# A change to a kernel

A Trainium2 kernel in raw Bass. Each change is traced through the code before it is run; then its result is given, and at the end why.

## The inputs

From the reference program:

~~~python
D_MODEL = 1024
BATCH = 1
SEQ = 256
DEPTH = 1
DEC_BATCH = 8
DEC_SEQ = 4
PAST_LEN = 256
PAGE_SIZE = 128
HEAD_DIM = 64
H_A = 8
HKV_A = 1
G_A = H_A // HKV_A
H_IDX = 8
D_IDX = 64
TOPK_A_MAX = 256
H_B = 8
HKV_B = 2
G_B = H_B // HKV_B
MOBA_BLOCK = 256
TOPK_B = 3
D_FF = 2752
ROPE_THETA = 10000.0
EPS = 1e-6
Q_BLOCK = 128
W_QA = H_A * HEAD_DIM
W_KA = HKV_A * HEAD_DIM
W_VA = HKV_A * HEAD_DIM
W_QI = H_IDX * D_IDX
W_KI = D_IDX
W_WI = H_IDX
W_QB = H_B * HEAD_DIM
W_KB = HKV_B * HEAD_DIM
W_VB = HKV_B * HEAD_DIM
N_IN = W_QA + W_KA + W_VA + W_QI + W_KI + W_WI + W_QB + W_KB + W_VB + 2 * D_MODEL
kernel_name = "hybrid_dsa_moba_macaron_step"
_drawn_inputs = setup_inputs
def setup_inputs(seed: int = 0) -> dict:
    key = jax.random.key(seed)
    ks = jax.random.split(key, 32)
    n_pages = PAST_LEN // PAGE_SIZE
    n_used = DEC_BATCH * n_pages
    n_pool = n_used + n_used // 4
    def nrm(k, shape, scale=1.0):
        return jax.random.normal(k, shape, jnp.float32) * scale
    def gain(k, shape):
        return 1.0 + 0.01 * jax.random.normal(k, shape, jnp.float32)
    page_table = jax.random.permutation(ks[7], n_pool)[:n_used].reshape(DEC_BATCH, n_pages).astype(jnp.int32)
    return {
        "x_prompt": nrm(ks[0], (BATCH, SEQ, D_MODEL)),
        "x_sample": nrm(ks[1], (DEC_BATCH, DEC_SEQ, D_MODEL)),
        "cache_k_a": nrm(ks[2], (DEPTH, n_pool, PAGE_SIZE, HKV_A, HEAD_DIM)),
        "cache_v_a": nrm(ks[3], (DEPTH, n_pool, PAGE_SIZE, HKV_A, HEAD_DIM)),
        "cache_kidx_a": nrm(ks[4], (DEPTH, n_pool, PAGE_SIZE, D_IDX)),
        "cache_k_b": nrm(ks[5], (DEPTH, n_pool, PAGE_SIZE, HKV_B, HEAD_DIM)),
        "cache_v_b": nrm(ks[6], (DEPTH, n_pool, PAGE_SIZE, HKV_B, HEAD_DIM)),
        "page_table": page_table,
        "ffn1_norm": gain(ks[8], (DEPTH, D_MODEL)),
        "ffn1_w_in": nrm(ks[9], (DEPTH, D_MODEL, 2 * D_FF), D_MODEL ** -0.5),
        "ffn1_w_out": nrm(ks[10], (DEPTH, D_FF, D_MODEL), D_FF ** -0.5),
        "mix_norm": gain(ks[11], (DEPTH, D_MODEL)),
        "w_in": nrm(ks[12], (DEPTH, D_MODEL, N_IN), D_MODEL ** -0.5),
        "q_norm_a": gain(ks[13], (DEPTH, HEAD_DIM)),
        "k_norm_a": gain(ks[14], (DEPTH, HEAD_DIM)),
        "q_norm_b": gain(ks[15], (DEPTH, HEAD_DIM)),
        "k_norm_b": gain(ks[16], (DEPTH, HEAD_DIM)),
        "gate_bias": nrm(ks[17], (DEPTH, 2 * D_MODEL), 0.01),
        "w_up_a": nrm(ks[18], (DEPTH, H_A * HEAD_DIM, D_MODEL), (H_A * HEAD_DIM) ** -0.5),
        "w_up_b": nrm(ks[19], (DEPTH, H_B * HEAD_DIM, D_MODEL), (H_B * HEAD_DIM) ** -0.5),
        "w_out": nrm(ks[20], (DEPTH, D_MODEL, D_MODEL), D_MODEL ** -0.5),
        "ffn2_norm": gain(ks[21], (DEPTH, D_MODEL)),
        "ffn2_w_in": nrm(ks[22], (DEPTH, D_MODEL, 2 * D_FF), D_MODEL ** -0.5),
        "ffn2_w_out": nrm(ks[23], (DEPTH, D_FF, D_MODEL), D_FF ** -0.5),
    }
def setup_inputs(seed=0):
    import zlib
    import numpy as np
    out = dict(_drawn_inputs(seed))
    spreads = {}
    factors = {'ffn1_norm': 7.722,
     'mix_norm': 4.898,
     'q_norm_a': 52.953,
     'k_norm_a': 32.371,
     'q_norm_b': 56.998,
     'k_norm_b': 22.032,
     'gate_bias': 64.0,
     'ffn2_norm': 42.088}
    for name, (base, spread) in spreads.items():
        noise = np.random.default_rng([zlib.crc32(name.encode()), seed]).standard_normal(out[name].shape)
        drawn = base * np.exp(spread * noise) if base else spread * noise
        out[name] = __import__('jax').numpy.asarray(drawn.astype(out[name].dtype))
    for name, factor in factors.items():
        out[name] = (out[name] * factor).astype(out[name].dtype)
    return out
~~~

## The kernel

This version passes the check below. Parts that the changes do not touch are left out, as marked.

~~~python
from contextlib import ExitStack
import numpy as np
import concourse.bass as bass
from concourse import mybir
F32 = mybir.dt.float32
F32R = mybir.dt.float32r
BF16 = mybir.dt.bfloat16
I32 = mybir.dt.int32
ALU = mybir.AluOpType
ACT = mybir.ActivationFunctionType
AX = mybir.AxisListType.X
P = 128
EPS = 1e-6
ROPE_THETA = 10000.0
NEG = -float(2.0 ** 100)
TAKEN = -3.0e38
TAKEN_LIMIT = -2.0e38
NP_TOK, N_SEQ, N_NEW = 256, 8, 4
NS_TOK = N_SEQ * N_NEW
N = NP_TOK + NS_TOK
PAST = 256
PAGE = 128
NPG = PAST // PAGE
HD = 64
HEADS = 8
TOPK_PROMPT = NP_TOK // 4
TOPK_SAMPLE = (PAST + N_NEW) // 4
NK_S = PAST + NS_TOK
D = 1024
KB = D // P
DFF = 2752
FB = -(-DFF // P)
FTAIL = DFF - (FB - 1) * P
TC = 256
NR, NU = 3, 4
AHEAD = NU
C_ID, C_SWAP, C_BLK, C_ONE = 0, P, 2 * P, 3 * P
C_COS, C_SIN = 4 * P, 4 * P + N
C_CAUSAL = C_SIN + N
C_MASKS = C_CAUSAL + 2 * P
C_EXP = C_MASKS + NK_S
C_EXPT = C_EXP + 2 * P
C_HSEL = C_EXPT + 2 * NS_TOK
C_ALL = C_HSEL + HEADS
def shape_constants():
# ... lines 46 to 48 left out
    pos = np.concatenate([np.arange(NP_TOK), np.tile(PAST + np.arange(N_NEW), N_SEQ)]).astype(np.float32)
    ang = (pos[None, :] * inv[:, None]).astype(np.float32)
    c[:, C_COS:C_COS + N] = np.tile(np.cos(ang), (4, 1))
    c[:, C_SIN:C_SIN + N] = np.tile(np.concatenate([-np.sin(ang), np.sin(ang)]), (2, 1))
# ... lines 53 to 93 left out
    def one(*cols):
        tiles.append([(0, P, 0, KB, a, w, "w_in", 0, s) for a, w, s in cols])
    ffn(1)
    first["P"] = len(tiles), len(units)
# ... lines 98 to 136 left out
U_QI, U_KA, U_KI, U_KB, U_VB, U_VW, U_QB, U_QA, U_GATE, U_END = 0, 4, 5, 6, 7, 8, 9, 13, 17, 33
NORMED = [U_KA, U_KB] + list(range(U_QB, U_QA + 4))
LAST_QUERY = {U_KB: 0, U_QB + 3: 1, U_QA + 3: 2}
ROTATED = [u for u in range(U_GATE) if u not in (U_VB, U_VW)]
GAIN_OF = {U_KA: 41, U_KB: 43} | {u: 42 for u in range(U_QB, U_QB + 4)} | {u: 40 for u in range(U_QA, U_QA + 4)}
GAIN_ROWS = 44
IDX, MOBA, DSA = 0, 1, 2
N_STEPS = 24
STEPS_OF_SLOT = {12 + i: [2 * i, 2 * i + 1] for i in range(4)} | {u: [u - 9] for u in range(17, U_END)}
KEY_SLOTS = {u: (2 * u - 2, 2 * u - 1) for u in range(1, 7)}
TOK_SLOT = 11
ROT_DELAY = 3
CHORE_SLOT, CHORES_PER_SLOT = 18, 3
def step_kind(m):
    kind, a = divmod(m, 8)
    return (kind, 1, a) if a < 4 else (kind, 0, a - 4) if a < 6 else (kind, 2, a - 6)
def step_heads(form, i):
    return (i // 2, [2 * (i % 2), 2 * (i % 2) + 1], 2 * P) if form == 1 else (i, [0, 1, 2, 3], P)
def out_group(m):
    kind, form, i = step_kind(m)
    g = (kind - 1) * 3 + {1: 0, 0: 1, 2: 2}[form]
    return g, i == {1: 3, 0: 1, 2: 1}[form]
def build(nc, a, o):
# ... lines 160 to 168 left out
    with ctx:
        sems = {}
        def sem(name):
            sems[name] = ctx.enter_context(nc.semaphore(name))
            return sems[name]
        here = [-(-nc.sbuf_base // 128) * 128]
        def sb(name, shape, dt=F32, at=None):
            size = int(np.prod(shape[1:])) * (2 if dt == BF16 else 4)
            where = here[0] if at is None else at
            t = nc.alloc_sbuf_tensor_at(name, shape, dt, offset=where)
            if at is None:
                here[0] += -(-size // 32) * 32
            return t, where
        def new(name, shape, dt=F32):
            return sb(name, shape, dt)[0]
# ... lines 184 to 198 left out
        ahi, _ = sb("ahi", [P, 4, N], F32R, at=blk(4))
        alo, _ = sb("alo", [P, 4, N], F32R, at=blk(16))
        gates, _ = sb("gates", [P, 16, N], at=blk(20))
# ... lines 202 to 206 left out
        ytok, _ = sb("ytok", [P, 3, D], at=at_kt)
        mhi, _ = sb("mhi", [P, KB, N], F32R, at=blk(36))
        mlo, _ = sb("mlo", [P, KB, N], F32R, at=at_kt)
        va_pg = new("va_pg", [P, N_SEQ * NPG, HD])
        vb_pg = new("vb_pg", [P, N_SEQ * NPG, P])
# ... lines 212 to 238 left out
        sel_s = new("sel_s", [NS_TOK, NK_S], BF16)
        nmax = new("nmax", [P, 4 * N_STEPS])
        rsum = new("rsum", [P, 4 * N_STEPS])
        rinv = new("rinv", [P, 4 * N_STEPS])
        wi_p = new("wi_p", [P, 2, HEADS])
        wsel = new("wsel", [P, 2, HEADS])
        wcol = new("wcol", [P, 2])
        wexp = new("wexp", [P, 2, NS_TOK])
        assert here[0] <= nc.sbuf_usable_end and end_kraw <= nc.sbuf_usable_end, (here, end_kraw, nc.sbuf_usable_end)
        ps = [ctx.enter_context(nc.psum_tensor(f"ps{i}", [P, 512], F32)) for i in range(8)]
        zloc = ([qi[:, i, :] for i in range(4)] + [kv[:, i, :] for i in range(5)]
                + [qb[:, i, :] for i in range(4)] + [qa[:, i, :] for i in range(4)])
        KT_OF = {IDX: 0, MOBA: 1, DSA: 2}
        Q_OF = {IDX: qi, MOBA: qb, DSA: qa}
        K_OF = {IDX: kv[:, 1, :], MOBA: kv[:, 2, :], DSA: kv[:, 0, :]}
        c_ = lambda at, n, rows_=P: cst[0:rows_, at:at + n]
        raw_in = [sem(f"raw_in{i}") for i in range(NR)]
        up_b_done, gated, x_rest_in = sem("up_b_done"), sem("gated"), sem("x_rest_in")
        (const_in, consts_in, x_in, rows_in, ptab_in, pages_in, out_done, gains_T, gains_ready, scaled_gains, masks_ready,
         xT_done, x_ready, squares_ready, ms_done, root_ready, rstd_ready, scaled, n_hi, n_lo,
         w_hi, w_lo, unit_done, gate_scaled, up_scaled, silu_done, pair_free, prod_ready, h_hi, h_lo, down_evac, keysT_done, keysT_act, keysT_dve,
         z_ready, zsq_ready, zg_ready, zms_done, zroot_ready, zrstd_ready, zn_ready, swapped, rot_ready, rot_cos, z_final, tok_T, tok_ready, wexp_ps, wexp_ready,
         qz_ready, qz_zero, logits_done, max_done, soft_done, idx_acc, score_ps, score_ready, sel_ready, rinv_ready,
         probs_ready, probsT_done, probsT_ready, pv_done, out_hi, out_lo, va2_ready, sig_ready, m_scaled, m_hi, m_lo,
         o_evac, yT_done, y_ready, dve_chain, act_chain, pool_chain, wi_ready) = [sem(s) for s in (
             "const_in consts_in x_in rows_in ptab_in pages_in out_done gains_T gains_ready scaled_gains masks_ready "
             "xT_done x_ready squares_ready ms_done root_ready rstd_ready scaled n_hi n_lo "
             "w_hi w_lo unit_done gate_scaled up_scaled silu_done pair_free prod_ready h_hi h_lo down_evac keysT_done keysT_act keysT_dve "
             "z_ready zsq_ready zg_ready zms_done zroot_ready zrstd_ready zn_ready swapped rot_ready rot_cos z_final tok_T tok_ready wexp_ps wexp_ready "
             "qz_ready qz_zero logits_done max_done soft_done idx_acc score_ps score_ready sel_ready rinv_ready "
             "probs_ready probsT_done probsT_ready pv_done out_hi out_lo va2_ready sig_ready m_scaled m_hi m_lo "
             "o_evac yT_done y_ready dve_chain act_chain pool_chain wi_ready").split()]
        LOOP_TILES, LOOP_UNITS, LOOP_PAIRS = 6, 12, 6
        G_LOOPS = FB // 2 // 3
        G_HEAD = 2
        D_LOOPS = D // TC // 2
        FIRST_SPLITS = {1: (0,), 5: (1,), 8: (2, 3)}
        MS_AFTER = (2, 1)
        MS_BANK = (7, 0, 7)
        BANKS_FREE = 3
        DOWN_FREE = 3
        UP_B_BANK = (7, 6, 2, 3)
        KEYS_BANK = (3, 0)
        def landed_per_turn(n):
            return landed[n + LOOP_TILES] - landed[n]
        def keys_of(g):
            return kt[:, g // 4, :, :].rearrange("p b k -> p (b k)")[:, (g % 4) * 512:(g % 4 + 1) * 512]
        def index_among(u, those):
            return those.index(u)
        def sample_columns(ap, kind, s):
            order = "p (b s m t) -> p s m b t" if kind == MOBA else "p (b m s t) -> p s m b t"
            return ap.rearrange(order, b=N_SEQ, m=4, s=2, t=N_NEW)[:, s]
        def z_bank(u):
            return (6, 7, 1, 2)[u] if u < 4 else 6 + u % 2
        def last_of_bank(u):
            return u - 2 if u >= 6 else u - 4
        def out_views(t, bank, kind, form):
            if form < 2:
                return [(t[:, :, form * P:(form + 1) * P], bank[:, :].rearrange("p (m q) -> p m q", m=4))]
            halves = [slice(s * HD, (s + 1) * HD) for s in range(2)]
            return [(t[h, :, NP_TOK:N].rearrange("p m (b t) -> p m b t", t=N_NEW),
                     sample_columns(bank[h, 0:2 * P], kind, s)) for s, h in enumerate(halves)]
        block = ctx.enter_context(nc.Block())
        @block.sync
        def _(sp):
# ... lines 304 to 318 left out
            sp.dma_start(xtok[0:NS_TOK, 2, :], a["x_sample"].rearrange("b t d -> (b t) d")).then_inc(x_in, 16)
            for cols, x_part_in in ((slice(0, D // 2), x_in), (slice(D // 2, D), x_rest_in)):
                sp.dma_start(xtok[:, 0:2, cols], a["x_prompt"].rearrange("b (t p) d -> p (b t) d", p=P)[:, :, cols])\
                    .then_inc(x_part_in, 16)
# ... lines 323 to 345 left out
        def _(pool):
            pool_ops = [0]
            def squares(r, ready, base):
                n = pool_ops[0]
                for k in range(KB + 1):
                    if k < KB:
# ... lines 352 to 354 left out
                        dst = sq_block[k % 2] if k else ssq
                        nc.gpsimd.tensor_tensor(dst, x[:, k, :], x[:, k, :], ALU.mult).then_inc(pool_chain, 1)
                    if k >= 2:
                        pool.wait_ge(pool_chain, n + 2 * k - 2)
# ... lines 359 to 380 left out
            def sample_queries(kind):
                if kind == IDX:
                    pool.wait_ge(keysT_done, 12)
                    nc.gpsimd.memset(qz[:], 0.0).then_inc(qz_zero, 1)
                    pool.wait_ge(qz_zero, 1)
                for s in range(2):
                    half = slice(s * HD, (s + 1) * HD)
                    dst = sample_columns(qz[half, kind, :], kind, s)
                    src = Q_OF[kind][half, :, NP_TOK:N].rearrange("p m (b t) -> p m b t", t=N_NEW)
                    nc.gpsimd.tensor_copy(dst, src).then_inc(qz_ready, 1)
                    pool.wait_ge(qz_ready, 2 * kind + s + 1)
            def weigh(m):
                kind, form, i = step_kind(m)
                nh, w = {1: (2, 2 * P), 0: (4, P), 2: (1, NK_S)}[form]
                pool.wait_ge(rinv_ready, m - 7)
                pool.wait_ge(soft_done, m + 1)
                pv = probs[:, m % 2, 0:nh * w].rearrange("p (h k) -> p h k", h=nh)
                r = rinv[:, 4 * m:4 * m + nh].unsqueeze(2).to_broadcast([P, nh, w])
                nc.gpsimd.tensor_tensor(pv, pv, r, ALU.mult).then_inc(probs_ready, 1)
            for u in range(U_END):
                if u - 1 != NORMED[-1]:
# ... lines 402 to 404 left out
                if u - ROT_DELAY in ROTATED:
                    i = index_among(u - ROT_DELAY, ROTATED)
                    z = zloc[u - ROT_DELAY]
                    pool.wait_ge(swapped, i + 1)
                    nc.gpsimd.tensor_tensor(z, z, c_(C_COS, N), ALU.mult).then_inc(rot_cos, 1)
                    pool.wait_ge(rot_cos, i + 1)
                    pool.wait_ge(rot_ready, i + 1)
                    nc.gpsimd.tensor_tensor(z, z, rot_tmp[:, i % 2, :], ALU.add).then_inc(z_final, 1)
                    if u - ROT_DELAY in LAST_QUERY:
                        pool.wait_ge(z_final, i + 1)
# ... lines 415 to 418 left out
                if u - 1 in NORMED:
                    i = index_among(u - 1, NORMED)
                    pool.wait_ge(zg_ready, i + 1)
                    pool.wait_ge(zrstd_ready, i + 1)
                    nc.gpsimd.tensor_tensor(zloc[u - 1], zloc[u - 1], roots[:, i % 2, :], ALU.mult).then_inc(zn_ready, 1)
                if u == TOK_SLOT:
                    pool.wait_ge(tok_ready, 3)
# ... lines 426 to 430 left out
        def _(act):
            act.dma_start(cst[:, 0:P], a["constants"][:, 0:P]).then_inc(const_in, 16)
            act.dma_start(rows[:], a["gain_rows"]).then_inc(rows_in, 16)
            def split_hi(v, it=0):
                n, c0, w, nk = units[v]
                step = 0 if isinstance(it, int) else landed_per_turn(n)
                act.wait_ge(raw_in[n % NR], landed[n] + step * it)
                if v >= NU:
                    act.wait_ge(unit_done, v - NU + 1 + LOOP_UNITS * it)
                nc.scalar.activation(whi[:, v % NU, 0:nk, 0:w], raw[:, n % NR, 0:nk, c0:c0 + w], ACT.Copy)\
                    .then_inc(w_hi, 1)
            preloads = [0]
            def preload(function):
                c = 5 + preloads[0]
                preloads[0] += 1
                nc.scalar.activation(eps_col[:, c:c + 1], eps_col[:, 0:1], function)
            def root(r):
                act.wait_ge(ms_done, r + 1)
                nc.scalar.activation(rms, ps[MS_BANK[r]][:, 0:N], ACT.Sqrt, bias=eps_col[:, 0:1]).then_inc(root_ready, 1)
            def norm_hi(r, k, it=0):
                act.wait_ge(scaled, KB * r + k + 1 + 4 * it)
                at = slice(k, k + 1) if isinstance(it, int) else bass.ds(4 * it + k, 1)
                nc.scalar.activation(nhi[:, at, :], tmp[:, k % 2, :, :], ACT.Copy).then_inc(n_hi, 1)
# ... lines 454 to 482 left out
            def gate_up(f):
                for p in range(G_HEAD):
                    pair(f, p)
                with act.Fori(0, G_LOOPS) as it:
                    for p in range(G_HEAD, G_HEAD + LOOP_PAIRS):
                        pair(f, p, it)
                for p in range(G_HEAD + G_LOOPS * LOOP_PAIRS, FB):
                    pair(f, p)
            def down_turn(it):
                v0 = first["D1"][1]
                for j in range(LOOP_UNITS):
                    if j % 6 >= 4:
                        norm_hi(1, 2 * (j // 6) + j % 6 - 4, it)
                    split_hi(v0 + j + AHEAD, it)
# ... lines 497 to 499 left out
            vp = first["P"][1]
            def attend(m):
                if 8 <= m - 2 < N_STEPS:
                    n = m - 2 - 8
                    act.wait_ge(probsT_done, n + 1)
                    if n >= 2:
                        act.wait_ge(pv_done, n - 1)
                    if step_kind(m - 2)[1] == 2:
                        nc.scalar.activation(probsT[:, n % 2, 0:256], ps[2 + n % 2][:, 0:256], ACT.Copy)
                        nc.scalar.activation(probsT[0:NS_TOK, n % 2, 256:384], ps[2 + n % 2][0:NS_TOK, 256:384],
                                             ACT.Copy).then_inc(probsT_ready, 1)
                    else:
                        nc.scalar.activation(probsT[:, n % 2, :], ps[2 + n % 2][:, :], ACT.Copy).then_inc(probsT_ready, 1)
                if m < N_STEPS:
                    kind, form, i = step_kind(m)
                    nh, w = {1: (2, 2 * P), 0: (4, P), 2: (1, NK_S)}[form]
                    if m >= 2:
                        k2, f2, i2 = step_kind(m - 2)
                        if k2 != IDX:
                            act.wait_ge(probsT_done, m - 2 - 8 + 1)
                        elif f2 != 2:
                            act.wait_ge(idx_acc, m - 2 + 1)
                        else:
                            act.wait_ge(score_ps, i2 + 1)
                    act.wait_ge(logits_done, m + 1)
                    if kind == IDX:
                        nc.scalar.activation(probs[:, m % 2, 0:nh * w], ps[m % 2][:, 0:nh * w], ACT.Relu).then_inc(soft_done, 1)
                    else:
                        act.wait_ge(max_done, m - 7)
                        for h in range(nh):
                            ins = nc.scalar.activation(probs[:, m % 2, h * w:(h + 1) * w], ps[m % 2][:, h * w:(h + 1) * w],
                                                       ACT.Exp, bias=nmax[:, 4 * m + h:4 * m + h + 1],
                                                       accum_out=rsum[:, 4 * m + h:4 * m + h + 1])
                        ins.then_inc(soft_done, 1)
            def outputs_hi(m):
                if 8 <= m - 2 < N_STEPS and out_group(m - 2)[1]:
                    g = out_group(m - 2)[0]
                    kind, form, _ = step_kind(m - 2)
                    act.wait_ge(pv_done, m - 2 - 8 + 1)
                    dst_t = bhi if kind == MOBA else ahi
                    for dst, src in out_views(dst_t, ps[5 - g % 2], kind, form):
                        ins = nc.scalar.activation(dst, src, ACT.Copy)
                    ins.then_inc(out_hi, 1)
            for u in range(U_END):
                last_root = u - 1 == NORMED[-1]
                for m in STEPS_OF_SLOT.get(u, []):
                    if not last_root:
                        attend(m)
                if u == TOK_SLOT:
                    for t in range(3):
# ... lines 550 to 557 left out
                for m in STEPS_OF_SLOT.get(u, []):
                    outputs_hi(m)
                if u == 0:
                    preload(ACT.Sqrt)
# ... lines 562 to 570 left out
                if u in NORMED:
                    i = index_among(u, NORMED)
                    z = zloc[u]
                    act.wait_ge(z_ready, u + 1)
                    if i >= 2:
                        act.wait_ge(zms_done, i - 1)
                    nc.scalar.activation(act_tmp[:, i % 2, 0, :], z, ACT.Square).then_inc(zsq_ready, 1)
                    act.wait_ge(zsq_ready, i + 1)
                    nc.scalar.activation(z, z, ACT.Copy, scale=gains[:, GAIN_OF[u]:GAIN_OF[u] + 1]).then_inc(zg_ready, 1)
                for g in KEY_SLOTS.get(u, ())[0:1]:
                    act.wait_ge(keysT_done, g + 1)
                    nc.scalar.activation(keys_of(g), ps[KEYS_BANK[0]][:, :], ACT.Copy).then_inc(keysT_act, 1)
                if last_root:
                    for m in STEPS_OF_SLOT.get(u, []):
                        attend(m)
            for m in (N_STEPS, N_STEPS + 1):
                attend(m)
                outputs_hi(m)
            preload(ACT.Sigmoid)
            vu = first["U"][1]
            act.wait_ge(z_ready, U_END)
            def gate(j):
                for b in (j, 8 + j):
                    nc.scalar.activation(gates[:, b, :], gates[:, b, :], ACT.Sigmoid,
                                         bias=gains[:, 24 + b:25 + b]).then_inc(sig_ready, 1)
            gate(0)
            for j in range(8):
                if j < 7:
                    gate(j + 1)
                split_hi(vu + j + AHEAD)
                act.wait_ge(m_scaled, j + 1)
                nc.scalar.activation(mhi[:, j, :], tmp[:, j % 2, 0, :], ACT.Copy).then_inc(m_hi, 1)
            vo = first["O"][1]
            for j in range(8):
                split_hi(vo + j + AHEAD)
                norm_hi(2, j)
            gate_up(2)
            vd = first["D2"][1]
            for j in range(2 * LOOP_UNITS):
                if vd + j + AHEAD < len(units):
                    split_hi(vd + j + AHEAD)
        @block.vector
        def _(dve):
            chained = [0]
            def link(ins):
                chained[0] += 1
                ins.then_inc(dve_chain, 1)
                dve.wait_ge(dve_chain, chained[0])
            def split_lo(v, it=0):
                n, c0, w, nk = units[v]
                dve.wait_ge(w_hi, v + 1 + LOOP_UNITS * it)
                nc.vector.tensor_tensor(wlo[:, v % NU, 0:nk, 0:w], raw[:, n % NR, 0:nk, c0:c0 + w],
                                        whi[:, v % NU, 0:nk, 0:w].bitcast(F32), ALU.subtract).then_inc(w_lo, 1)
# ... lines 624 to 629 left out
            for c in (40, 42):
                nc.vector.tensor_scalar(gains[:, c:c + 1], gains[:, c:c + 1], HD ** -0.5, None, ALU.mult).then_inc(scaled_gains, 1)
            def scale(r, k, ready, base, it=0):
                dve.wait_ge(ready, base + k + 1 + 4 * it)
                if isinstance(it, int):
                    at, g = slice(k, k + 1), slice(8 * r + k, 8 * r + k + 1)
                    if k >= 2:
                        dve.wait_ge(n_lo, KB * r + k - 1)
                else:
                    at, g = bass.ds(4 * it + k, 1), bass.ds(4 * it + 8 * r + k, 1)
                    dve.wait_ge(n_lo, KB * r + k - 1 + 4 * it)
                nc.vector.tensor_scalar(tmp[:, k % 2, :, :], x[:, at, :], gains[:, g], None, ALU.mult).then_inc(scaled, 1)
            def norm_lo(r, k, it=0):
                dve.wait_ge(n_hi, KB * r + k + 1 + 4 * it)
                at = slice(k, k + 1) if isinstance(it, int) else bass.ds(4 * it + k, 1)
                nc.vector.tensor_tensor(nlo[:, at, :], tmp[:, k % 2, :, :], nhi[:, at, :].bitcast(F32),
                                        ALU.subtract).then_inc(n_lo, 1)
            def inverse_rms(r):
                dve.wait_ge(root_ready, r + 1)
                link(nc.vector.reciprocal(rstd[:], rms))
            for k in range(KB + 1):
                if k < KB:
                    scale(0, k, x_ready, 0)
                if k:
                    norm_lo(0, k - 1)
                for v in FIRST_SPLITS.get(k, ()):
                    split_lo(v)
            dve.wait_ge(consts_in, 16)
            nc.vector.tensor_copy(idb[:], c_(C_ID, P)).then_inc(masks_ready, 1)
            nc.vector.tensor_copy(causalb[:], c_(C_CAUSAL, 2 * P)).then_inc(masks_ready, 1)
            def pair(f, p, it=0):
# ... lines 661 to 668 left out
                nc.vector.tensor_tensor(act_tmp[0:w, p % 2, 0, :], ps[2 * (p % 3)][0:w, 0:N], rstd[0:w, :],
                                        ALU.mult).then_inc(gate_scaled, 1)
                if gp >= 2:
                    dve.wait_ge(h_lo, gp - 1 + LOOP_PAIRS * it)
                nc.vector.tensor_tensor(tmp[0:w, p % 2, 0, :], ps[2 * (p % 3) + 1][0:w, 0:N], rstd[0:w, :],
                                        ALU.mult).then_inc(pair_free, 1)
                if p:
                    split_lo(v - 1 + AHEAD, it)
                dve.wait_ge(silu_done, gp + 1 + LOOP_PAIRS * it)
                dve.wait_ge(pair_free, gp + 1 + BANKS_FREE + LOOP_PAIRS * it)
                nc.vector.tensor_tensor(tmp[0:w, p % 2, 0, :], act_tmp[0:w, p % 2, 0, :], tmp[0:w, p % 2, 0, :],
                                        ALU.mult).then_inc(prod_ready, 1)
                if p:
                    split_lo(v + AHEAD, it)
# ... lines 683 to 686 left out
            def gate_up(f):
                for p in range(G_HEAD):
                    pair(f, p)
                with dve.Fori(0, G_LOOPS) as it:
                    for p in range(G_HEAD, G_HEAD + LOOP_PAIRS):
                        pair(f, p, it)
                for p in range(G_HEAD + G_LOOPS * LOOP_PAIRS, FB):
                    pair(f, p)
# ... lines 695 to 724 left out
            def top_k(work, rounds, final, mask, kind_final):
                r = work.shape[0]
                def one_round(n):
                    link(nc.vector.max(best[0:r, :], work[:]))
                    if n == rounds - 1 and kind_final:
                        link(nc.vector.memset(best[0:r, kind_final:8], TAKEN))
                    link(nc.vector.match_replace(work[:], best[0:r, :], work[:], TAKEN))
                def finish():
                    link(nc.vector.tensor_scalar(work[:], work[:], TAKEN_LIMIT, NEG, ALU.is_gt, ALU.mult))
                    nc.vector.tensor_tensor(final[:], work[:], mask, ALU.add).then_inc(sel_ready, 1)
                return [lambda n=n: one_round(n) for n in range(rounds)] + [finish]
            chores = (top_k(acc1, TOPK_PROMPT // 8, sel1, c_(C_CAUSAL, 2 * P), 0)
                      + top_k(acc0, TOPK_PROMPT // 8, sel0, c_(C_CAUSAL + P, P), 0)
                      + top_k(acc_s, -(-TOPK_SAMPLE // 8), sel_s, c_(C_MASKS, NK_S, NS_TOK), TOPK_SAMPLE % 8))
            def attend(m):
                if 8 <= m < N_STEPS:
                    kind, form, i = step_kind(m)
                    nh, w = {1: (2, 2 * P), 0: (4, P), 2: (1, NK_S)}[form]
                    dve.wait_ge(logits_done, m + 1)
                    nc.vector.tensor_reduce(nmax[:, 4 * m:4 * m + nh], ps[m % 2][:, 0:nh * w].rearrange("p (h k) -> p h k", h=nh),
                                            AX, ALU.max, negate=True).then_inc(max_done, 1)
                if m == 8:
                    dve.wait_ge(score_ps, 2)
                    nc.vector.tensor_tensor(acc_s[:], ps[3][0:NS_TOK, 0:NK_S], c_(C_MASKS, NK_S, NS_TOK), ALU.add)\
                        .then_inc(score_ready, 1)
                    dve.wait_ge(score_ready, 1)
            def attend_late(m):
# ... lines 752 to 767 left out
                if 8 <= m < N_STEPS:
                    nh = {1: 2, 0: 4, 2: 1}[step_kind(m)[1]]
                    dve.wait_ge(soft_done, m + 1)
                    nc.vector.reciprocal(rinv[:, 4 * m:4 * m + nh], rsum[:, 4 * m:4 * m + nh]).then_inc(rinv_ready, 1)
            def outputs_lo(m):
                if 8 <= m - 2 < N_STEPS and out_group(m - 2)[1]:
                    g = out_group(m - 2)[0]
                    kind, form, _ = step_kind(m - 2)
                    dve.wait_ge(out_hi, g + 1)
                    lo_t, hi_t = (blo, bhi) if kind == MOBA else (alo, ahi)
                    for (dst, src), (hi, _) in zip(out_views(lo_t, ps[5 - g % 2], kind, form),
                                                   out_views(hi_t, ps[5 - g % 2], kind, form)):
                        ins = nc.vector.tensor_tensor(dst, src, hi.bitcast(F32), ALU.subtract)
                    ins.then_inc(out_lo, 1)
            for u in range(U_END):
                for m in STEPS_OF_SLOT.get(u, []):
                    attend(m)
                if u >= CHORE_SLOT:
                    for _ in range(CHORES_PER_SLOT):
# ... lines 787 to 796 left out
                bank = ps[z_bank(u)]
                if u < U_GATE:
                    w = units[vp + u][2]
                    nc.vector.tensor_tensor(zloc[u][0:w], bank[0:w, 0:N], rstd[0:w, :], ALU.mult).then_inc(z_ready, 1)
                else:
                    nc.vector.tensor_tensor(gates[:, u - U_GATE, :], bank[:, 0:N], rstd[:], ALU.mult).then_inc(z_ready, 1)
                if u:
                    split_lo(vp + u + AHEAD)
                for m in STEPS_OF_SLOT.get(u, []):
                    outputs_lo(m)
                if u - ROT_DELAY in ROTATED:
                    i = index_among(u - ROT_DELAY, ROTATED)
                    dve.wait_ge(swapped, i + 1)
                    if i >= 2:
                        dve.wait_ge(z_final, i - 1)
                    nc.vector.tensor_tensor(rot_tmp[:, i % 2, :], ps[4][:, 0:N], c_(C_SIN, N), ALU.mult).then_inc(rot_ready, 1)
                if last_root:
                    for m in STEPS_OF_SLOT.get(u, []):
# ... lines 815 to 822 left out
                if u == TOK_SLOT:
                    dve.wait_ge(tok_ready, 3)
                    nc.vector.tensor_scalar(wi_p[:], tok[:, 0:2, 448:456], HEADS ** -0.5, HD ** -0.5,
                                            ALU.mult, ALU.mult).then_inc(wi_ready, 1)
                    dve.wait_ge(wi_ready, 1)
                    dve.wait_ge(wexp_ps, 1)
                    hs = c_(C_HSEL, HEADS).unsqueeze(1).to_broadcast([P, 2, HEADS])
                    link(nc.vector.tensor_tensor(wsel[:], ps[3][:, 0:2 * HEADS].rearrange("p (g h) -> p g h", g=2), hs, ALU.mult))
                    link(nc.vector.tensor_reduce(wcol[:], wsel[:], AX, ALU.add))
                    link(nc.vector.tensor_scalar(wcol[:], wcol[:], HEADS ** -0.5, HD ** -0.5, ALU.mult, ALU.mult))
                    for g in range(2):
                        nc.vector.tensor_scalar(wexp[:, g, :], c_(C_EXPT + g * NS_TOK, NS_TOK), wcol[:, g:g + 1], None,
                                                ALU.mult).then_inc(wexp_ready, 1)
            for m in (N_STEPS, N_STEPS + 1):
                outputs_lo(m)
            assert not chores
            vu = first["U"][1]
            def merged_lo(j):
                dve.wait_ge(m_hi, j + 1)
                nc.vector.tensor_tensor(mlo[:, j, :], tmp[:, j % 2, 0, :], mhi[:, j, :].bitcast(F32), ALU.subtract).then_inc(m_lo, 1)
            def gate_b(j):
                dve.wait_ge(sig_ready, 2 * j + 2)
                dve.wait_ge(up_b_done, j + 1)
                nc.vector.tensor_tensor(gates[:, 8 + j, :], gates[:, 8 + j, :], ps[UP_B_BANK[j % 4]][:, 0:N],
                                        ALU.mult).then_inc(gated, 1)
            gate_b(0)
            for j in range(8):
                dve.wait_ge(unit_done, vu + j + 1)
                nc.vector.tensor_tensor(gates[:, j, :], gates[:, j, :], ps[j % 2][:, 0:N], ALU.mult).then_inc(gated, 1)
                dve.wait_ge(gated, 2 * j + 2)
                nc.vector.tensor_tensor(tmp[:, j % 2, 0, :], gates[:, j, :], gates[:, 8 + j, :], ALU.add).then_inc(m_scaled, 1)
                if j < 7:
                    gate_b(j + 1)
                if j < 6:
                    split_lo(vu + j + AHEAD)
                merged_lo(j)
            for j in (6, 7):
                split_lo(vu + j + AHEAD)
            vo = first["O"][1]
            for j in range(8):
                dve.wait_ge(unit_done, vo + j + 1)
                nc.vector.tensor_tensor(x[:, j, :], ps[4 + j % 2][:, 0:N], x[:, j, :], ALU.add).then_inc(o_evac, 1)
                scale(2, j, o_evac, 0)
                if j < 6:
                    split_lo(vo + j + AHEAD)
                norm_lo(2, j)
            for j in (6, 7):
                split_lo(vo + j + AHEAD)
            gate_up(2)
            def y_out(k):
                dve.wait_ge(yT_done, k + 1)
                bank = ps[k % 2]
                nc.vector.tensor_copy(ytok[:, 0:2, k * P:(k + 1) * P], bank[:, 0:2 * P].rearrange("p (t c) -> p t c", t=2))
                nc.vector.tensor_copy(ytok[0:NS_TOK, 2, k * P:(k + 1) * P], bank[0:NS_TOK, 2 * P:3 * P]).then_inc(y_ready, 1)
# ... lines 877 to 881 left out
        def _(pe):
            def unit(v, out, xs, it=0, kl=None, start=True, stop=True, wait_x=None, done=None):
                n, c0, w, nk = units[v]
                pe.wait_ge(w_lo, v + 1 + LOOP_UNITS * it)
                ks = range(nk) if kl is None else kl
                for i, k in enumerate(ks):
                    if wait_x:
                        wait_x(k)
                    hi, lo, r = xs(k)
                    h, l = whi[0:r, v % NU, k, 0:w], wlo[0:r, v % NU, k, 0:w]
                    nc.tensor.matmul(out[0:w, 0:N], h, hi, start=start and i == 0, stop=False)
                    nc.tensor.matmul(out[0:w, 0:N], h, lo, start=False, stop=False)
                    ins = nc.tensor.matmul(out[0:w, 0:N], l, hi, start=False, stop=stop and i == len(ks) - 1)
                ins.then_inc(unit_done if done is None else done, 1)
# ... lines 896 to 899 left out
            for k in range(KB):
                if k == 0:
                    pe.wait_ge(x_in, 32)
                if k == KB // 2:
                    pe.wait_ge(x_rest_in, 16)
                if k >= 4:
                    pe.wait_ge(x_ready, k - 3)
# ... lines 907 to 911 left out
            def mean_square(r):
                if r == 0:
                    pe.wait_ge(consts_in, 16)
                pe.wait_ge(squares_ready, r + 1)
                nc.tensor.matmul(ps[MS_BANK[r]][:, 0:N], c_(C_ONE, P), ssq, start=True, stop=True).then_inc(ms_done, 1)
            normed = lambda k: (nhi[:, k, :], nlo[:, k, :], P)
            def pair(f, p, it=0, r=None):
                v = first[f"G{f}"][1] + 2 * p
                pe.wait_ge(pair_free, (f - 1) * FB + p + 1 + LOOP_PAIRS * it)
                for g in range(2):
                    wait_x = (lambda k: pe.wait_ge(n_lo, KB * r + k + 1)) if r is not None and g == 0 else None
                    unit(v + g, ps[2 * (p % 3) + g], normed, it, wait_x=wait_x)
                    if p < G_HEAD and 2 * p + g == MS_AFTER[f - 1]:
                        mean_square((0, 2)[f - 1])
            def gate_up(f, r):
                for p in range(G_HEAD):
                    pair(f, p, r=r if p == 0 else None)
                with pe.Fori(0, G_LOOPS) as it:
                    for p in range(G_HEAD, G_HEAD + LOOP_PAIRS):
                        pair(f, p, it)
                for p in range(G_HEAD + G_LOOPS * LOOP_PAIRS, FB):
                    pair(f, p)
# ... lines 934 to 946 left out
            def keys_T(g):
                if g == 0:
                    pe.wait_ge(pages_in, 16 * 7 * N_SEQ * NPG)
                if g == 1:
                    pe.wait_ge(root_ready, 2)
                if g >= 2:
                    pe.wait_ge((keysT_act, keysT_dve)[g % 2], g // 2)
                for j in range(4):
                    ins = nc.tensor.transpose(ps[KEYS_BANK[g % 2]][:, j * P:(j + 1) * P], kraw[:, g // 4, (g % 4) * 4 + j, :], ident)
                ins.then_inc(keysT_done, 1)
# ... lines 957 to 1002 left out
            def sample_scores():
                pe.wait_ge(wexp_ready, 2)
                for g in range(2):
                    pe.wait_ge(soft_done, 6 + g + 1)
                    nc.tensor.matmul(ps[3][0:NS_TOK, 0:NK_S], wexp[:, g, :], probs[:, g, 0:NK_S],
                                     start=g == 0, stop=g == 1).then_inc(score_ps, 1)
            def probs_T(m):
                if 8 <= m < N_STEPS:
                    n = m - 8
                    form = step_kind(m)[1]
                    pr = probs[:, m % 2, :]
                    pe.wait_ge(probs_ready, n + 1)
                    if n >= 2:
                        pe.wait_ge(probsT_ready, n - 1)
                    if n == 1:
                        pe.wait_ge(score_ready, 1)
                    bank = ps[2 + n % 2]
                    if form == 2:
                        for j in range(2):
                            nc.tensor.transpose(bank[:, j * P:(j + 1) * P], pr[:, j * P:(j + 1) * P], ident)
                        ins = nc.tensor.transpose(bank[0:NS_TOK, 2 * P:3 * P], pr[:, PAST:NK_S], ident)
                    else:
                        for j in range(4):
                            ins = nc.tensor.transpose(bank[:, j * P:(j + 1) * P], pr[:, j * P:(j + 1) * P], ident)
                    ins.then_inc(probsT_done, 1)
            def outputs(m):
                if 8 <= m < N_STEPS:
                    n = m - 8
                    kind, form, i = step_kind(m)
                    g, _ = out_group(m)
                    bank = ps[5 - g % 2]
                    pe.wait_ge(probsT_ready, n + 1)
                    if i == 0 and g >= 2:
                        pe.wait_ge(out_lo, g - 1)
                    if n == 0:
                        pe.wait_ge(zroot_ready, len(NORMED))
                    if g == 1 and i == 0:
                        pe.wait_ge(rot_ready, len(ROTATED))
                    pT = probsT[:, n % 2, :]
                    if form == 2:
                        if kind == DSA and i == 0:
                            pe.wait_ge(va2_ready, 2)
                        v_new = va2[:, :] if kind == DSA else tok[0:NS_TOK, 2, 256:384]
                        cols = slice(i * P, (i + 1) * P)
                        nc.tensor.matmul(bank[:, cols], v_new, pT[0:NS_TOK, 2 * P:3 * P], start=True, stop=False)
                        for b in range(4):
                            for j in range(NPG):
                                pg = (4 * i + b) * NPG + j
                                last = b == 3 and j == NPG - 1
                                rhs = pT[:, j * P + 32 * b:j * P + 32 * b + 32]
                                dst = slice(i * P + 32 * b, i * P + 32 * b + 32)
                                if kind == MOBA:
                                    ins = nc.tensor.matmul(bank[:, dst], vb_pg[:, pg, :], rhs, start=False, stop=last)
                                else:
                                    for s in range(2):
                                        ins = nc.tensor.matmul(bank[s * HD:(s + 1) * HD, dst], va_pg[:, pg, :], rhs,
                                                               start=False, stop=last)
                    else:
                        half, blocks, w = step_heads(form, i)
                        vc = 384 if kind == DSA else 256 + half * HD
                        for j, b in enumerate(blocks):
                            for t in range(w // P):
                                ins = nc.tensor.matmul(bank[half * HD:(half + 1) * HD, b * P:(b + 1) * P],
                                                       tok[:, t, vc:vc + HD], pT[:, (j * (w // P) + t) * P:(j * (w // P) + t + 1) * P],
                                                       start=t == 0, stop=t == w // P - 1)
                    ins.then_inc(pv_done, 1)
            vp = first["P"][1]
            for u in range(U_END):
                for m in STEPS_OF_SLOT.get(u, []):
                    logits(m)
                if u == TOK_SLOT:
                    pe.wait_ge(z_final, index_among(U_KB, ROTATED) + 1)
                    pe.wait_ge(z_ready, U_VW + 1)
                    for t in range(3):
                        r = P if t < 2 else NS_TOK
# ... lines 1078 to 1081 left out
                if u >= 4:
                    pe.wait_ge(z_ready, last_of_bank(u) + 1)
                wait_x = (lambda k: pe.wait_ge(n_lo, KB + k + 1)) if u == 0 else None
                unit(vp + u, ps[z_bank(u)], normed, wait_x=wait_x)
                if u == 0:
                    mean_square(1)
# ... lines 1088 to 1102 left out
                    for g in range(2):
                        ins = nc.tensor.matmul(ps[3][:, g * HEADS:(g + 1) * HEADS], c_(C_EXP + g * P, P, NS_TOK),
                                               tok[0:NS_TOK, 2, 448:456], start=True, stop=True)
                    ins.then_inc(wexp_ps, 1)
                for g in KEY_SLOTS.get(u, ()):
                    keys_T(g)
                for m in STEPS_OF_SLOT.get(u, []):
                    if m == 7:
                        sample_scores()
                    outputs(m - 2)
                    probs_T(m - 1)
            vu = first["U"][1]
            up_a = lambda j: unit(vu + j, ps[j % 2], lambda k: (ahi[:, k, :], alo[:, k, :], P), kl=range(4))
            up_b = lambda j: unit(vu + j, ps[UP_B_BANK[j % 4]], lambda k: (bhi[:, k - 4, :], blo[:, k - 4, :], P),
                                  kl=range(4, 8), done=up_b_done)
            pe.wait_ge(out_lo, 3)
            pe.wait_ge(z_ready, U_END - 1)
            up_b(0)
            outputs(N_STEPS - 2)
            probs_T(N_STEPS - 1)
            pe.wait_ge(z_ready, U_END)
            up_b(1)
            outputs(N_STEPS - 1)
            up_b(2)
            up_b(3)
            pe.wait_ge(out_lo, 6)
            for j in range(8):
                if j >= 4:
                    pe.wait_ge(gated, 2 * j - 6)
                    up_b(j)
                if j >= 2:
                    pe.wait_ge(m_scaled, j - 1)
                up_a(j)
            vo = first["O"][1]
            for j in range(8):
                if j >= 2:
                    pe.wait_ge(o_evac, j - 1)
                wait_x = (lambda k: pe.wait_ge(m_lo, k + 1)) if j == 0 else None
                unit(vo + j, ps[4 + j % 2], lambda k: (mhi[:, k, :], mlo[:, k, :], P), wait_x=wait_x)
            gate_up(2, 2)
            def y_T(k):
                pe.wait_ge(down_evac, DOWN_FREE + KB + k + 1)
                if k >= 2:
                    pe.wait_ge(y_ready, k - 1)
                for t in range(3):
                    r = P if t < 2 else NS_TOK
                    ins = nc.tensor.transpose(ps[k % 2][0:r, t * P:(t + 1) * P], x[:, k, t * P:t * P + r], ident)
                ins.then_inc(yT_done, 1)
            def y_T_before(q):
                for k in (2 * q - 2, 2 * q - 1):
                    y_T(k)
            down_turn(2, 0, 0, between=lambda e, it: y_T_before(1) if e == 3 else None)
            down_turn(2, 0, 2, between=lambda e, it: y_T_before(2 + e // 3) if e % 3 == 0 else None)
            for k in range(KB - 2, KB):
                y_T(k)
INPUTS = ("x_prompt x_sample cache_k_a cache_v_a cache_kidx_a cache_k_b cache_v_b page_table ffn1_w_in "
          "ffn1_w_out w_in w_up_a w_up_b w_out ffn2_w_in ffn2_w_out").split()
WIDE_GAINS = "ffn1_norm mix_norm ffn2_norm gate_bias".split()
HEAD_GAINS = "q_norm_a k_norm_a q_norm_b k_norm_b".split()
LAYER_WEIGHTS = "ffn1_w_in ffn1_w_out w_in w_up_a w_up_b w_out ffn2_w_in ffn2_w_out".split()
def kernel(**inputs):
# ... lines 1164 to 1167 left out
    for name in INPUTS:
        v = np.ascontiguousarray(inputs[name])
        arrays[f"in_{name}"] = v
        a[name] = nc.dram_tensor(f"in_{name}", v.shape, mybir.dt.from_np(v.dtype), kind="ExternalInput").ap()
# ... lines 1172 to 1174 left out
    rows += [np.tile(np.asarray(inputs[n]).reshape(1, HD), (1, 2)) for n in HEAD_GAINS]
    arrays["in_gain_rows"] = np.ascontiguousarray(np.concatenate(rows))
    a["gain_rows"] = nc.dram_tensor("in_gain_rows", (GAIN_ROWS, P), F32, kind="ExternalInput").ap()
    arrays["in_constants"] = shape_constants()
    a["constants"] = nc.dram_tensor("in_constants", (P, C_ALL), F32, kind="ExternalInput").ap()
# ... lines 1180 to 1184 left out
    for name, shape in returned:
        t = nc.dram_tensor(f"out_{name}", shape, F32, kind="ExternalOutput").ap()
# ... lines 1187 to 1195 left out
~~~

## The check

Each version is built for the chip and then run in the instruction-level simulator with its race detector on. The run must end, and the outputs must be finite and agree with the reference within bounds. A version can fail by a data race, a semaphore race, a deadlock, NaN or inf, wrong values, a read of memory that it has not written, or a refusal by the build. The simulator fills memory that was never written with NaN and refuses most reads of bytes that still belong to an earlier tile.

## Change 1, to the kernel above

~~~diff
--- before.py
+++ after.py
@@ -253,7 +253,7 @@
         K_OF = {IDX: kv[:, 1, :], MOBA: kv[:, 2, :], DSA: kv[:, 0, :]}
         c_ = lambda at, n, rows_=P: cst[0:rows_, at:at + n]
         raw_in = [sem(f"raw_in{i}") for i in range(NR)]
-        up_b_done, gated, x_rest_in = sem("up_b_done"), sem("gated"), sem("x_rest_in")
+        up_b_done, a_gated, b_gated, x_rest_in = [sem(s) for s in "up_b_done a_gated b_gated x_rest_in".split()]
         (const_in, consts_in, x_in, rows_in, ptab_in, pages_in, out_done, gains_T, gains_ready, scaled_gains, masks_ready,
          xT_done, x_ready, squares_ready, ms_done, root_ready, rstd_ready, scaled, n_hi, n_lo,
          w_hi, w_lo, unit_done, gate_scaled, up_scaled, silu_done, pair_free, prod_ready, h_hi, h_lo, down_evac, keysT_done, keysT_act, keysT_dve,
@@ -272,11 +272,12 @@
         G_LOOPS = FB // 2 // 3
         G_HEAD = 2
         D_LOOPS = D // TC // 2
-        FIRST_SPLITS = {1: (0,), 5: (1,), 8: (2, 3)}
+        FIRST_SPLITS = {4: (0,), 7: (1,), 8: (2, 3)}
         MS_AFTER = (2, 1)
         MS_BANK = (7, 0, 7)
         BANKS_FREE = 3
         DOWN_FREE = 3
+        UP_A_BANK = (0, 1, 4, 5)
         UP_B_BANK = (7, 6, 2, 3)
         KEYS_BANK = (3, 0)
         def landed_per_turn(n):
@@ -583,23 +584,26 @@
                 if last_root:
                     for m in STEPS_OF_SLOT.get(u, []):
                         attend(m)
-            for m in (N_STEPS, N_STEPS + 1):
-                attend(m)
-                outputs_hi(m)
             preload(ACT.Sigmoid)
+            attend(N_STEPS)
             vu = first["U"][1]
-            act.wait_ge(z_ready, U_END)
             def gate(j):
                 for b in (j, 8 + j):
+                    act.wait_ge(z_ready, U_GATE + b + 1)
                     nc.scalar.activation(gates[:, b, :], gates[:, b, :], ACT.Sigmoid,
                                          bias=gains[:, 24 + b:25 + b]).then_inc(sig_ready, 1)
             gate(0)
+            attend(N_STEPS + 1)
+            gate(1)
+            gate(2)
+            outputs_hi(N_STEPS + 1)
+            gate(3)
             for j in range(8):
-                if j < 7:
-                    gate(j + 1)
                 split_hi(vu + j + AHEAD)
                 act.wait_ge(m_scaled, j + 1)
                 nc.scalar.activation(mhi[:, j, :], tmp[:, j % 2, 0, :], ACT.Copy).then_inc(m_hi, 1)
+                if j < 4:
+                    gate(j + 4)
             vo = first["O"][1]
             for j in range(8):
                 split_hi(vo + j + AHEAD)
@@ -833,8 +837,6 @@
                     for g in range(2):
                         nc.vector.tensor_scalar(wexp[:, g, :], c_(C_EXPT + g * NS_TOK, NS_TOK), wcol[:, g:g + 1], None,
                                                 ALU.mult).then_inc(wexp_ready, 1)
-            for m in (N_STEPS, N_STEPS + 1):
-                outputs_lo(m)
             assert not chores
             vu = first["U"][1]
             def merged_lo(j):
@@ -844,24 +846,30 @@
                 dve.wait_ge(sig_ready, 2 * j + 2)
                 dve.wait_ge(up_b_done, j + 1)
                 nc.vector.tensor_tensor(gates[:, 8 + j, :], gates[:, 8 + j, :], ps[UP_B_BANK[j % 4]][:, 0:N],
-                                        ALU.mult).then_inc(gated, 1)
+                                        ALU.mult).then_inc(b_gated, 1)
             gate_b(0)
+            gate_b(1)
+            outputs_lo(N_STEPS + 1)
+            gate_b(2)
+            gate_b(3)
             for j in range(8):
                 dve.wait_ge(unit_done, vu + j + 1)
-                nc.vector.tensor_tensor(gates[:, j, :], gates[:, j, :], ps[j % 2][:, 0:N], ALU.mult).then_inc(gated, 1)
-                dve.wait_ge(gated, 2 * j + 2)
+                nc.vector.tensor_tensor(gates[:, j, :], gates[:, j, :], ps[UP_A_BANK[j % 4]][:, 0:N],
+                                        ALU.mult).then_inc(a_gated, 1)
+                dve.wait_ge(a_gated, j + 1)
+                dve.wait_ge(b_gated, j + 1)
                 nc.vector.tensor_tensor(tmp[:, j % 2, 0, :], gates[:, j, :], gates[:, 8 + j, :], ALU.add).then_inc(m_scaled, 1)
-                if j < 7:
-                    gate_b(j + 1)
                 if j < 6:
                     split_lo(vu + j + AHEAD)
                 merged_lo(j)
+                if j < 4:
+                    gate_b(j + 4)
             for j in (6, 7):
                 split_lo(vu + j + AHEAD)
             vo = first["O"][1]
             for j in range(8):
                 dve.wait_ge(unit_done, vo + j + 1)
-                nc.vector.tensor_tensor(x[:, j, :], ps[4 + j % 2][:, 0:N], x[:, j, :], ALU.add).then_inc(o_evac, 1)
+                nc.vector.tensor_tensor(x[:, j, :], ps[7 - j % 2][:, 0:N], x[:, j, :], ALU.add).then_inc(o_evac, 1)
                 scale(2, j, o_evac, 0)
                 if j < 6:
                     split_lo(vo + j + AHEAD)
@@ -1112,7 +1120,7 @@
                     outputs(m - 2)
                     probs_T(m - 1)
             vu = first["U"][1]
-            up_a = lambda j: unit(vu + j, ps[j % 2], lambda k: (ahi[:, k, :], alo[:, k, :], P), kl=range(4))
+            up_a = lambda j: unit(vu + j, ps[UP_A_BANK[j % 4]], lambda k: (ahi[:, k, :], alo[:, k, :], P), kl=range(4))
             up_b = lambda j: unit(vu + j, ps[UP_B_BANK[j % 4]], lambda k: (bhi[:, k - 4, :], blo[:, k - 4, :], P),
                                   kl=range(4, 8), done=up_b_done)
             pe.wait_ge(out_lo, 3)
@@ -1128,17 +1136,18 @@
             pe.wait_ge(out_lo, 6)
             for j in range(8):
                 if j >= 4:
-                    pe.wait_ge(gated, 2 * j - 6)
+                    pe.wait_ge(b_gated, j - 3)
                     up_b(j)
-                if j >= 2:
-                    pe.wait_ge(m_scaled, j - 1)
+                    pe.wait_ge(a_gated, j - 3)
                 up_a(j)
             vo = first["O"][1]
             for j in range(8):
                 if j >= 2:
                     pe.wait_ge(o_evac, j - 1)
+                else:
+                    pe.wait_ge(b_gated, 5 + j)
                 wait_x = (lambda k: pe.wait_ge(m_lo, k + 1)) if j == 0 else None
-                unit(vo + j, ps[4 + j % 2], lambda k: (mhi[:, k, :], mlo[:, k, :], P), wait_x=wait_x)
+                unit(vo + j, ps[7 - j % 2], lambda k: (mhi[:, k, :], mlo[:, k, :], P), wait_x=wait_x)
             gate_up(2, 2)
             def y_T(k):
                 pe.wait_ge(down_evac, DOWN_FREE + KB + k + 1)
~~~

### Trace

**Step 1. Hunks in order.**
- `gated` becomes `a_gated` and `b_gated`, one more semaphore.
- `FIRST_SPLITS` moves split 0 from k=1 to k=4 and split 1 from k=5 to k=7. `UP_A_BANK = (0, 1, 4, 5)` is new.
- ACT tail: the (24, 25) loop is dissolved and interleaved with `gate(0..3)`. The wait on `z_ready` moves into `gate`. `gate(j + 4)` now follows the `mhi` copy.
- DVE tail: `outputs_lo` is kept only for 25 and interleaved with `gate_b(0..3)`. Products with `ps[UP_A_BANK[j % 4]]` count on `a_gated`. `gate_b(j + 4)` comes at the end of trips 0 to 3. The O evacuation reads `ps[7 - j % 2]`.
- PE: `up_a` gets new banks, and its waits are on `a_gated` and `b_gated`. O units write banks 7 and 6, with `b_gated` waits for j = 0 and 1.

**Step 2. Semaphore supply.** The seven name lines hold 11+9+14+15+10+11+7 = 77. With 3 `raw_in` and 4 others the total is 84, against the 256 that the Trainium skill's overview gives. All printed uses of `gated` are renamed.

**Step 3. FIRST_SPLITS.** On DVE, trip k=4 runs `scale(0,4)`, `norm_lo(0,3)`, `split_lo(0)`; k=7 runs split 1; k=8 runs 2 and 3. The order 0,1,2,3 holds, so `w_lo` still counts units. Can DVE's lateness block anything it waits for? Its waits here are on `x_ready`, `n_hi`, `n_lo` and `w_hi`. PE's transposes precede its first unit, so `x_ready` does not need `w_lo`. The ACT side of this start is partly left out. `split_hi` for units 0 to 3 waits only on `raw_in`, since `v >= NU` is false, so a delayed `split_lo(0)` closes no cycle in the printed lines.

**Step 4. Removed calls.** Were the dropped (24) calls live? `outputs_hi(24)` examines step 22: form 2, i=0, and `out_group(22)[1]` is False, so it did nothing. The same holds for `outputs_lo(24)`. Step 23 gives g=5, True, bank `ps[4]`, and both 25 calls survive. Both `attend(24)` and `attend(25)` survive on ACT. Six groups still raise `out_lo` to 6: slot 32 handles step 21, which is g=4.

**Step 5. ACT gates.** `gate(0)` waits `z_ready` 18, then 26. DVE raises it once per slot, so `gates[:, b, :]`, written in slot 17+b, is counted at 18+b. b=7 needs 25, b=15 needs 33. That is exact. DVE may still write other columns, which are disjoint from those ACT rewrites. Preloading Sigmoid before `attend(24)` leaves only Copy there. The Trainium skill's ScalarE page says cheap functions such as copy are in every set.

**Step 6. Order before the loops: a deadlock?** `attend(24)` needs `probsT_done` 15 and `pv_done` 13, both from PE slot 32 or before (`outputs(21)`, `probs_T(22)`). PE then does `up_b(0)`, `outputs(22)` with `probsT_ready` 15, and `probs_T(23)`. `attend(25)` needs `probsT_done` 16 and `pv_done` 14, met by PE without `gate_b`. `outputs(23)` then gives `pv_done` 16 for `outputs_hi(25)`, giving `out_hi` 6. DVE reaches `outputs_lo(25)` after `gate_b(1)`, which needs `sig_ready` 4 (`gate(1)` is before `outputs_hi`) and `up_b_done` 2 (before `outputs(23)`). It then needs `sig_ready` 6 and 8 and `up_b_done` 3 and 4, and PE issues `up_b(2)` and `up_b(3)` before `pe.wait_ge(out_lo, 6)`. `split_lo(vp + u + AHEAD)` at u=32 covers vu+3. No cycle.

**Step 7. Loop trips.** At j=0, ACT `split_hi(vu+4)` waits `unit_done` vu+1 from `up_a(0)`, which follows `up_b(0)` on PE, so both readers of that weight slot are done. DVE multiplies, adds, does `split_lo(vu+4)` and `merged_lo(0)`, then `gate_b(4)`. That last needs `up_b_done` 5 and `sig_ready` 10. PE at j=4 waits `b_gated` 1, already raised, and `w_lo` vu+5, raised before `gate_b(4)`. ACT issues `gate(4)` after the first `mhi` copy. At j=3, `gate_b(7)` needs `up_b(7)`: `b_gated` 4, `w_lo` vu+8 from this trip's split, and before it `up_a(6)` with `a_gated` 3. All are met. At j=7, `unit_done` vu+8 needs `a_gated` 4 only.

**Step 8. Operands of the products.** `gates[:, j, :]` is multiplied without its own signal wait. `gate_b(j)` precedes it on DVE and waits `sig_ready` 2j+2, covering both halves. The add needs two same-engine results; `a_gated` j+1 and `b_gated` j+1 both count in order, which also respects the Trainium skill's VectorE warning that the DRAIN after every DVE op is no read-after-write fence. The rewrite of `tmp[:, j % 2]` at j+2 follows `merged_lo(j)`, which waited `m_hi` j+1, so ACT has read it.

**Step 9. up_a banks.** Banks 0 and 1 last held logits 22 and 23. Their Exp reads feed `soft_done`, then the weighing that `probs_T(23)` waits on. Bank 4 held g=5 and bank 5 held g=4; both ACT and DVE reads end before `out_lo` 6, waited before `up_a(0)`. Could reuse at j=4..7 catch an unread product? `pe.wait_ge(a_gated, j - 3)` gives 1,2,3,4 for banks 0,1,4,5, matching products 0 to 3. The dropped `m_scaled` wait protected nothing else in `up_a`.

**Step 10. up_b banks.** Waits 1,2,3,4 match banks 7,6,2,3. First use: bank 7 after `z_ready` 32, bank 6 after 33, bank 2 after `probsT_ready` 15, bank 3 after 16.

**Step 11. O in banks 7 and 6.** The last contents are `up_b(4)` and `up_b(5)`. `pe.wait_ge(b_gated, 5 + j)` gives 5 and 6, the exact readers. From j=2, `o_evac` j-1 frees the bank used two units ago, and the DVE read names the same `7 - j % 2`.

**Step 12. After O.** Bank 7 is also `MS_BANK[2]`. Can `mean_square(2)` overwrite unit vo+6? It comes after g=1 of pair 0, and g=0 waited `n_lo` up to 24. `norm_lo(2,7)` follows `scale(2,7)`, which waits `o_evac` 8, so both banks are evacuated. The f=2 pairs now meet `up_a` leftovers in banks 0,1,4,5, where `pair_free` 23 to 25 is already met from before. The O unit's `m_lo` 8 implies `m_scaled` 8, hence `a_gated` 8 and `b_gated` 8; every leftover has been read. `down_turn` is partly left out, but it starts after these banks are clear.

**Step 13. Weighing.** No fault found. The riskiest access is the O unit's write of bank 7 while `gate_b(4)` may be reading it, closed by `pe.wait_ge(b_gated, 5 + j)`. The mean-square write into that bank is closed by the `n_lo` wait. What remains is the hidden ACT start and any unseen use of the renamed semaphore. The forecast is a pass.

Verdict before the run: it passes the check (chance of passing: 93 in 100).

### Result

The version passed the check.

## Why change 1 passed

A near version failed with a data race:

~~~text
PsumBankConflict: PSUM bank conflict (core 0): DVE READ(ps4) and the earlier PE WRITE(ps4) both use PSUM bank 4, partitions 0-31, and nothing orders them: the earlier instruction is PE instruction #2956 and engine DVE is only synchronized with PE instructions through #2929.
Prior Instruction I-5989 :  PE Matmult out=[dt.float32@ps4_set:[[512, 128], [1, 288]]] in=[dt.float32r@mhi_72_set+1152:[[2304, 128], [1, 288]], dt.float32r@wlo_51_set+1536:[[4096, 128], [1, 128]]] start_tensor_calc=False stop_tensor_calc=False tile_size=(128, 128) tile_position=(0, 0) 
[cut]
~~~

From that version to this one:

~~~diff
--- before.py
+++ after.py
@@ -870,5 +870,5 @@
             for j in range(8):
                 dve.wait_ge(unit_done, vo + j + 1)
-                nc.vector.tensor_tensor(x[:, j, :], ps[4 + j % 2][:, 0:N], x[:, j, :], ALU.add).then_inc(o_evac, 1)
+                nc.vector.tensor_tensor(x[:, j, :], ps[7 - j % 2][:, 0:N], x[:, j, :], ALU.add).then_inc(o_evac, 1)
                 scale(2, j, o_evac, 0)
                 if j < 6:
@@ -1145,6 +1145,8 @@
                 if j >= 2:
                     pe.wait_ge(o_evac, j - 1)
+                else:
+                    pe.wait_ge(b_gated, 5 + j)
                 wait_x = (lambda k: pe.wait_ge(m_lo, k + 1)) if j == 0 else None
-                unit(vo + j, ps[4 + j % 2], lambda k: (mhi[:, k, :], mlo[:, k, :], P), wait_x=wait_x)
+                unit(vo + j, ps[7 - j % 2], lambda k: (mhi[:, k, :], mlo[:, k, :], P), wait_x=wait_x)
             gate_up(2, 2)
             def y_T(k):
~~~

The weakest point is the hand-over from the U units to the O units. `UP_A_BANK = (0, 1, 4, 5)` puts `up_a(6)` in bank 4 and `up_a(7)` in bank 5, and DVE's products 6 and 7 read them late.

The near version wrote O units to `ps[4 + j % 2]` with no bank wait for the first two. O unit 0 begins on `m_lo` 1, which can be raised long before product 6 has read bank 4. The message shows this: a PE matmul reading `mhi` and `wlo` wrote ps4, and a DVE read of ps4 was ordered with PE only through #2929, not #2956. The DVE reader is likely product 6; the cut message does not name it.

This version uses `ps[7 - j % 2]` on both engines. Banks 7 and 6 were last filled by `up_b(4)` and `up_b(5)`, whose readers end on `b_gated` 5 and 6, and `pe.wait_ge(b_gated, 5 + j)` waits for exactly these. From j = 2, `o_evac` frees each bank. O unit 0 can therefore overlap products 6 and 7 without sharing their banks.

The rule that two engines may not touch one PSUM bank and quadrant unordered comes from the message and from the Trainium skill's PSUM page.

On a chip. No chip run of this version is shown, and a pass in the simulator leaves that open.

The trace in hindsight. The forecast was right. Step 11 decided it, with step 12 for the mean square in bank 7. Neither says why bank 4 would have been unsafe, namely the late product 6.

Step 13 is false in "while `gate_b(4)` may be reading it". Before `up_a(7)` PE has waited `a_gated` 4. Product 3, which raises it, follows `gate_b(4)`, `gate_b(5)` and `gate_b(6)` on DVE's strict FIFO queue, so `b_gated` 5 and 6 are normally already met. The choice of bank carries the safety and the wait states it explicitly.

The pass settles, for the simulator, the doubts about the left-out ACT start in step 3, the unseen uses of `gated`, and `down_turn` in step 12.

To carry over. When a unit's output moves to other PSUM banks, name the last reader of each bank at the next phase's first write and find the wait on that reader. A wait on operands such as `m_lo` does not show that the output bank has been read, unless the count waited for comes after that read.
